# A change to a kernel

A Trainium2 kernel in raw Bass. Each change is traced through the code before it is run; then its result is given, and at the end why.

## The inputs

From the reference program:

~~~python
D_MODEL = 2048
BATCH = 1
SEQ = 256
DEPTH = 1
DEC_BATCH = 8
DEC_SEQ = 8
PAST_LEN = 2048
PAGE_SIZE = 128
SSM_WIDTH = 1024
SSM_GROUP_SIZE = 16
SSM_GROUPS = SSM_WIDTH // SSM_GROUP_SIZE
SSM_STATE = 64
DT_MIN = 0.001
DT_MAX = 0.1
HEAD_DIM = 128
HEADS_PER_GROUP = 4
WINDOWS = (128, 512, 2048)
DILATIONS = (1, 4, 16)
N_DIL_GROUPS = len(WINDOWS)
N_ATTN_HEADS = N_DIL_GROUPS * HEADS_PER_GROUP
QKV_WIDTH = N_ATTN_HEADS * HEAD_DIM
ATTN_OUT_WIDTH = HEADS_PER_GROUP * HEAD_DIM
ATTN_Q_BLOCK = 128
IN_SPLITS = (SSM_WIDTH, SSM_WIDTH + QKV_WIDTH, SSM_WIDTH + 2 * QKV_WIDTH,
             SSM_WIDTH + 3 * QKV_WIDTH, SSM_WIDTH + 3 * QKV_WIDTH + D_MODEL)
IN_WIDTH = SSM_WIDTH + 3 * QKV_WIDTH + 2 * D_MODEL
PEER_HEADS = 8
PEER_N_KEYS = 128
PEER_EXPERTS = PEER_N_KEYS ** 2
PEER_TOPK = 16
PEER_HALF_DIM = 128
PEER_QUERY_DIM = 2 * PEER_HALF_DIM
PEER_TOKEN_BLOCK = 128
DEEPNORM_ALPHA = (2.0 * DEPTH) ** 0.25
DEEPNORM_BETA = (8.0 * DEPTH) ** -0.25
LN_EPS = 1e-5
~~~

The reference program's inputs, by name, type and shape:

~~~text
x_prompt: float32 [1, 256, 2048]
x_sample: float32 [8, 8, 2048]
cache_kv_w128: float32 [8, 128, 2, 4, 128]
cache_kv_w512: float32 [8, 512, 2, 4, 128]
cache_kv_w2048: float32 [8, 2048, 2, 4, 128]
state_ssm: float32 [8, 64, 64, 2]
w_in: float32 [2048, 9728]
ssm_log_dt: float32 [64]
ssm_a_re: float32 [64, 64]
ssm_a_im: float32 [64, 64]
ssm_b_re: float32 [64, 64, 16]
ssm_b_im: float32 [64, 64, 16]
ssm_c_re: float32 [64, 16, 64]
ssm_c_im: float32 [64, 16, 64]
ssm_d: float32 [1024]
ssm_w_glu: float32 [1024, 1024]
w_branch_ssm: float32 [1024, 2048]
w_branch_attn: float32 [512, 2048]
w_out: float32 [2048, 2048]
ln1_g: float32 [2048]
ln1_b: float32 [2048]
peer_w_q: float32 [2048, 2048]
peer_sub_keys_1: float32 [128, 128]
peer_sub_keys_2: float32 [128, 128]
peer_u: float32 [16384, 2048]
peer_v: float32 [16384, 2048]
ln2_g: float32 [2048]
ln2_b: float32 [2048]
~~~

## The kernel

This version passes the check below. Parts that the changes do not touch are left out, as marked.

~~~python
from contextlib import ExitStack, contextmanager
import numpy as np
import concourse.bass as bass
from concourse import mybir
F32 = mybir.dt.float32
I32 = mybir.dt.int32
U32 = mybir.dt.uint32
ALU = mybir.AluOpType
ACT = mybir.ActivationFunctionType
AX = mybir.AxisListType
P = 128
D = 2048
KT = D // P
SEQ = 256
NB, NS = 8, 8
SAMPLE = NB * NS
T = SEQ + SAMPLE
PT = SEQ // P
HALF = D // 2
WS = 1024
QUADS = WS // P
STILES = 64 * 64 // P
PER_QUAD = STILES // QUADS
NFIN = 1 + NB
HD = 128
NG, NJ = 3, 4
WINDOWS, DILS = (128, 512, 2048), (1, 4, 16)
NHEAD = NG * NJ
QKV_TILES = 3 * NHEAD
CLASSES = (1, 4, NS)
CBLK = sum(CLASSES)
PAIRS = NJ // 2
LANES = 4
SPLIT = 5
CPARTS = ((0, 4), (4, 7), (7, 10), (10, CBLK))
CRING = len(CPARTS)
CSTEPS = NB // 2
CACHE_W = LANES * 4 * P
SUBS = 2 * len(CPARTS) * CSTEPS
FAR = 1.0e30
PH, PK, PTOP = 8, 128, 16
EXPERTS = PH * PTOP
HEADS = PT * PH
H_DVE = 3
H_ACT = KT - H_DVE
PAIRED = PH // 2
EA = PAIRED * PTOP
LAG = 2
AHEAD = 24
ROWS = HEADS * PTOP
DIAGS = 4
URING, VRING = 4, 8
VA = 4
ALPHA = 2.0 ** 0.25
EPS = 1e-5
NEG = -3.0e38
ROUND = 1.5 * 2.0 ** 23
TWO_PI_HI = 6.28125
TWO_PI_LO = 2.0 * float(np.pi) - TWO_PI_HI
PI_SAFE = 3.1415925
RING = 4
WSLOT = KT * P
PER_HEAD = 3 * NG
N_PRE = 8
N_SSM = N_PRE + 3 * QUADS
SSM_ORDER = [("u", 0)]
for _q in range(QUADS):
    SSM_ORDER += [("head", 2 * _q)] + ([("u", _q + 1)] if _q + 1 < QUADS else []) + [("head", 2 * _q + 1)]
SSM_AT = {t: n for n, t in enumerate(SSM_ORDER)}
assert N_PRE + len(SSM_ORDER) == N_SSM
FILL = 4
O_FILL = N_PRE + 2 * QUADS
N_X = QUADS + QKV_TILES
N_GLU = N_X + QUADS // 2
A_GS, A_GA, A_BS = 0, KT, 2 * KT
A_BA = A_BS + QUADS
A_OUT = A_BA + NJ
A_Q = A_OUT + KT
A_ALL = A_Q + KT
N_B = N_GLU + A_ALL
N_MERGE = N_B + 3 * KT
N_OUT = N_MERGE + KT
N_ALL = N_OUT + KT
assert N_GLU % RING == 0 and A_ALL % RING == 0
_R, _U = list(range(RING)), list(range(RING, 2 * RING))
HOME = (_U[:2] + _R) * 5 + _U[:2]
HOME += _U[2:] + _R + _U[:2] + _R
HOME += (_U + _R) * ((A_ALL - A_OUT) // (2 * RING))
assert len(HOME) == A_ALL and HOME[-RING:] == _R
BEFORE = [max((b for b in range(c) if HOME[b] == HOME[c]), default=None) for c in range(A_ALL)]
TURN = [HOME[:c].count(HOME[c]) + (N_GLU // RING if HOME[c] < RING else 0) + 1 for c in range(A_ALL)]
RING_USES = N_GLU // RING + HOME.count(0)
assert all(HOME.count(k) == HOME.count(0) for k in _R)
LAST_IN = [max(c for c in range(A_ALL) if HOME[c] == k) for k in range(2 * RING)]
SLOTS_B = 2 * KT
A_PRE = 6
QPARTS = KT // 2
A_DOTS = [4] * 4 + [3] * 12 + [2] * 3 + [0] * 13
# ... lines 99 to 105 stand in the diff
assert U_TO[-1] == EA and V_WIDE < V_TO[-1] + N_ADDS <= EA
assert min(i for i in range(SLOTS_B) if V_TO[i] > V_WIDE) > min(i for i in range(SLOTS_B) if U_TO[i] == EA)
LATE = 6
TOP_1, TOP_2 = 4, 16
HEAD_DOTTED = [next(i for i in range(SLOTS_B) if U_TO[i] >= (h + 1) * PTOP) for h in range(PAIRED)]
assert all(V_TO[i] <= PTOP * sum(d < i for d in HEAD_DOTTED) for i in range(SLOTS_B))
FILLS = N_X - N_SSM
HEAD_EVAC = [max(N_SSM, N_SSM - O_FILL + PER_HEAD * (j + 1)) for j in range(NJ)]
assert HEAD_EVAC[PAIRS - 1] == N_SSM and HEAD_EVAC[-1] == N_X
SLOTS = 12
assert FILLS == SLOTS
GATES_AT = {0: (0,), 1: (1,), 3: (2,), 5: (3,), 6: (4,), 7: (5,), 8: (6, 7)}
class Chain:
    def __init__(self, eng, sem):
        self.eng, self.sem, self.done, self.base, self.i, self.per = eng, sem, 0, 0, None, 0
    def link(self, ins):
        self.done += 1
        ins.then_inc(self.sem, 1)
        if self.i is None:
            self.eng.wait_ge(self.sem, self.done)
        else:
            self.eng.wait_ge(self.sem, self.i * self.per + self.done)
    @contextmanager
    def loop(self, steps, per):
        base = self.done
        with self.eng.Fori(0, steps) as i:
            self.i, self.per = i, per
            yield i
        assert self.done - base == per, (self.done - base, per)
        self.i, self.done = None, base + steps * per
class Region:
    def __init__(self, arena, lo, hi):
        self.arena, self.at, self.hi = arena, lo, hi
    def take(self, *shape):
        n = int(np.prod(shape))
        lo = self.at
        self.at += n + n % 2
        assert self.at <= self.hi, (self.at, self.hi, shape)
        v = self.arena[:, lo:lo + n]
        if len(shape) > 1:
            c = "abcd"[:len(shape)]
            v = v.rearrange(f"p ({' '.join(c)}) -> p {' '.join(c)}", **dict(zip(c[1:], shape[1:])))
        return v
def spread(ap, dim, n):
    shape = list(ap.shape)
    return ap.unsqueeze(dim).to_broadcast(shape[:dim] + [n] + shape[dim:])
def layer_kernel(nc, A, O):
    with ExitStack() as ctx:
        COLS = 53200
        arena = ctx.enter_context(nc.sbuf_tensor("arena", [P, COLS], F32))
        ps = ctx.enter_context(nc.psum_tensor("ps", [P, 8, 512], F32))
        def sem(name):
# ... lines 158 to 164 stand in the diff
        lo_g = r.at
        gT = r.take(QUADS, T)
        lo_a = r.at
        r = Region(arena, lo_a, COLS)
        rot = r.take(2, STILES, SEQ)
        hi_rot = r.at
        mag = r.take(STILES)
        fre_z, fim_z = (r.take(STILES + PER_QUAD) for _ in range(2))
        fre, fim = fre_z[:, 0:STILES], fim_z[:, 0:STILES]
        h0m = r.take(STILES, 2, NB)
        rotx = r.take(2, 2, T)
        magx = r.take(2, T)
        mask = r.take(T)
        lo_m = r.at
        m1 = r.take(2, T)
        m2 = r.take(2, T)
        gw = r.take(2, T)
        hs = r.take(2, 2, T)
        hi_m = r.at
        uq = r.take(2, T)
        ypre = r.take(T)
        braw = r.take(2, P)
        craw = r.take(2, P)
        bbq = r.take(2, P)
        btq = r.take(2, P)
        ccq = r.take(2, P)
        dskip = r.take(QUADS)
        lo_fin = COLS - STILES * 2 * NFIN
        assert r.at <= lo_fin
        fin = Region(arena, lo_fin, COLS).take(STILES, 2, NFIN)
        r = Region(arena, lo_qkv + 8 * T, lo_g)
        half = r.take(2, STILES, SEQ // 2)
        r = Region(arena, lo_m, hi_m)
        s_h0 = r.take(STILES, 2, NB)
        s_dt, s_are, s_aim, s_x, s_n, s_r, s_u, s_sin, s_cos, s_br, s_bi, s_den, s_p, s_q = (
            r.take(STILES) for _ in range(14))
        r = Region(arena, lo_a, hi_rot)
        cache = r.take(CRING, CACHE_W)
        lo_qz = r.at
        qz0 = [r.take(NB * 40) for _ in range(2)]
        qz1 = [r.take(NB * 136) for _ in range(2)]
        qz2 = [r.take(SAMPLE * 33) for _ in range(2)]
        hi_qz = r.at
        pt0 = r.take(NG, P)
        pt1 = r.take(NG * PT, P)
        r = Region(arena, hi_rot, COLS)
        so = r.take(QUADS, T)
        dist = r.take(NG, SEQ)
        dist_c = r.take(NG, P)
        dist_n = r.take(NG, SAMPLE)
        slopes = r.take(NJ, NG)
        slopes_s = r.take(PAIRS, NG)
        vtok = r.take(PT, NG, P)
        vnew = r.take(NG, P)
        s0 = r.take(NG, P)
        sc = r.take(NG, P)
        sn = r.take(NG, SAMPLE)
        scn = arena[:, r.at - NG * (P + SAMPLE):r.at]
        st = r.take(3, 4)
        sig = r.take(2, T)
        s1 = r.take(NG, SEQ)
        ptc = r.take(NG, P)
        ptn = r.take(NG, SAMPLE)
        osamp = r.take(P)
        assert r.at <= lo_fin
        def at(lo, *shape):
            return Region(arena, lo, COLS).take(*shape)
        segs = [lo_qkv + (PER_HEAD * j + 1) * T for j in range(NJ)]
        ub = [at(lo, D) for lo in segs]
        diag = at(segs[0] + D, DIAGS, P)
        qh = at(segs[1] + D, 2, SEQ)
        r = Region(arena, segs[2] + D, segs[2] + 8 * T)
        k12 = r.take(2, PK)
        adiag = r.take(P)
        joined = r.take(P)
        r = Region(arena, segs[3] + D, segs[3] + 8 * T)
        pairs = r.take(SAMPLE)
        onesm = r.take(P)
        iota = r.take(PTOP)
        ln1 = r.take(2, KT)
        lo_v = lo_a
        lo_acc = lo_v + (VA - 1) * D
        lo_h = lo_acc + D
        lo_m = lo_h + D
# ... lines 249 to 255 stand in the diff
        def v_home(e):
            return (ub if v_in_u(e) else vb)[e % VA]
        U_EXTRA = sum(v_in_u(e) for e in range(EA)) // URING
        r = Region(arena, lo_v, lo_acc)
        y_a, h_a = r.take(HALF), r.take(HALF)
        hT_a = r.take(KT, SAMPLE)
        q_a = r.take(HALF)
        qT_a = r.take(2 * PAIRED, P)
        x_a = r.take(HALF)
        r = Region(arena, lo_acc, lo_m)
        sig_a = r.take(2, HALF)
        prod_a = r.take(2, HALF)
        r = Region(arena, lo_m, lo_gg)
        m_a = r.take(HALF)
        mT_a = r.take(KT, SAMPLE)
# ... lines 271 to 280 stand in the diff
        htok = [at(hi_rot, D), at(lo_gg, D)]
        lo_sx = hi_rot + QUADS * T
        sx = at(lo_sx, PT, 2 * PH, PK)
        sx_a = at(lo_sx, 2 * PAIRED, PK)
        rest = at(lo_sx, HALF)
        r = Region(arena, lo_sx + HALF, lo_sx + D)
        var, rv, rs, nt = (r.take(SEQ) for _ in range(4))
        r = Region(arena, lo_sx + PT * 2 * PH * PK, COLS)
        v16 = r.take(2, PTOP)
        i16 = r.take(2, PTOP)
        if16 = r.take(2, PTOP)
        t16 = r.take(PTOP)
        p16 = r.take(PTOP)
        ab = r.take(2, PTOP)
        abf = r.take(2, PTOP)
        e12 = r.take(2, PTOP)
        gsum = r.take(PAIRED)
        gsum_b, ginv = r.take(HEADS), r.take(1)
        oh = r.take(2, PTOP, PTOP)
        cand = r.take(PTOP, PTOP)
        sc2 = r.take(2, PK)
        eidx = r.take(PT, EXPERTS)
        gate = r.take(PT, EXPERTS)
        idxs = r.take(2, 2, 8)
        act_ = r.take(2 * PTOP)
        gel = r.take(HEADS, PTOP)
        wgt = r.take(PTOP)
        eidx_a, gate_a, act_a, gel_a, wgt_a = (r.take(EA) for _ in range(5))
        bns = r.take(4, 6)
        bna = r.take(2)
        bnx = r.take(2)
        lnr = r.take(4)
        wsem = [sem(f"weights_{k}") for k in range(RING)]
        csem = wsem + [sem(f"chunks_{k}") for k in range(RING)]
        chunk_at = [ring[:, k, :] for k in range(RING)] + ub
        first_stored = sem("first_heads_stored")
        used = sem("tile_multiplied")
        evac = sem("tile_evacuated")
        x_in = [sem(f"x_in_{c}") for c in range(4)]
        small_in = sem("ssm_small_in")
        dvc, poc = sem("dve_chain"), sem("pool_chain")
        su_dt, su_trig, su_rot, su_act = sem("dt"), sem("trig"), sem("tables"), sem("setup_act")
        su_arg = sem("trig_args")
        idx_ready = sem("expert_indices")
        b_in, c_in = sem("b_in"), sem("c_in")
        bb_ready, bt_done, bt_ready = sem("b_scaled"), sem("b_transposed"), sem("b_staged")
        cc_ready = sem("c_staged")
        bu_ready, bu_free = sem("bu_ready"), sem("bu_free")
        rotx_ready, magx_ready = sem("rotx_ready"), sem("magx_ready")
        h_ready, y_done, fin_done = sem("h_ready"), sem("y_done"), sem("final_copied")
        ypre_ready, g_ready = sem("ypre_ready"), sem("gelu_ready")
        stored = sem("outputs_stored")
        sig_ready, so_ready, glu_done = sem("glu_sigmoid"), sem("s5_out"), sem("glu_multiplied")
        att_in = sem("attention_constants")
        cache_in = [sem(f"cache_in_{k}") for k in range(CRING)]
        cache_used = sem("cache_used")
        qz_zero, qs_ready, qz_ready = sem("qz_zero"), sem("qs"), sem("qz")
        vt_done, vt_ready = sem("v_transposed"), sem("v_token_major")
        sc0_done, sc1_done = sem("scores_0"), sem("scores_1")
        mx, ex = sem("softmax_max"), sem("softmax_exp")
        p_ready = sem("probabilities")
        pt_done, pt_ready = sem("p_transposed"), sem("p_staged")
        o_done, o_ready = sem("attended"), sem("attention_out")
        os_ready = sem("sample_attention_staged")
        sg_ready, merged = sem("gates_sigmoid"), sem("merged")
        ln_in = sem("ln1_in")
        resid, mean_done, cent, sq_ready, var_done = (
            sem("residual"), sem("mean"), sem("centred"), sem("squared"), sem("variance"))
        rv_ready, rs_ready, nrm, h_done = sem("rv"), sem("rsqrt"), sem("normed"), sem("h_feature")
        h_rest = sem("h_last_features")
        qh_ready, psc_done, sx_ready = sem("query_staged"), sem("subkey_scores"), sem("scores_out")
        a_in, a_sig, a_m = sem("sample_in"), sem("sample_gates"), sem("sample_merged")
        a_t, a_tr, a_h, packed = (
            sem("sample_transposed"), sem("sample_staged"), sem("sample_h"), sem("sample_h_packed"))
        a_q, a_sxd, a_sx = sem("sample_queries"), sem("sample_subkeys"), sem("sample_scores")
        stat_in, stat_done = sem("half_statistics"), sem("statistics_joined")
        a_sq, a_rt = sem("sample_variance"), sem("sample_rsqrt")
        a_idx, a_gelu, a_summed = sem("sample_indices"), sem("sample_gelu"), sem("sample_summed")
        ua_used, va_used, a_f, ya_ready = (
            sem("sample_u_used"), sem("sample_v_used"), sem("sample_f"), sem("sample_y"))
        ht_done, ht_ready = sem("h_transposed"), sem("h_token_major")
        peer_in = sem("peer_small_in")
        gd_ready, ge_ready = sem("gate_diff"), sem("gate_exp")
        usem = [sem(f"u_rows_{k}") for k in range(URING)]
        vsem = [sem(f"v_rows_{k}") for k in range(VRING)]
# ... lines 366 to 377 left out
        def _(sp):
# ... lines 379 to 393 left out
            for n in range(RING, N_PRE):
                sp.wait_ge(used, n - RING + 1)
# ... lines 396 to 401 left out
            for m, (kind, x) in enumerate(SSM_ORDER):
                sp.wait_ge(used, N_PRE + m - RING + 1)
# ... lines 404 to 413 left out
            for n in range(N_SSM, N_SSM + RING - 1):
                sp.wait_ge(used, n - RING + 1)
# ... lines 416 to 424 left out
            for n in range(N_SSM + RING - 1, N_GLU):
                sp.wait_ge(used, n - RING + 1)
# ... lines 427 to 432 left out
            def chunks(lo, hi):
                for c in range(lo, hi):
                    k = HOME[c]
                    if BEFORE[c] is not None:
                        sp.wait_ge(used, N_GLU + BEFORE[c] + 1)
                    elif k < RING:
                        sp.wait_ge(used, N_GLU - RING + k + 1)
# ... lines 440 to 446 left out
            def stream(lo, hi):
                assert (hi - lo) % RING == 0 and lo % RING == 0
                with sp.Fori(0, (hi - lo) // RING) as i:
                    for k in range(RING):
                        sp.wait_ge(used, i * RING + (lo - RING + k + 1))
# ... lines 452 to 464 left out
            for hh in range(2):
                for c in range(2):
                    sp.dma_start(htok_a[hh * SAMPLE:(hh + 1) * SAMPLE, c * HALF:(c + 1) * HALF],
                                 h_a[c * SAMPLE:(c + 1) * SAMPLE, :]).then_inc(packed, 16)
            chunks(A_Q + 2 * RING, A_ALL)
            for n in range(N_B, N_MERGE):
                sp.wait_ge(used, n - RING + 1)
# ... lines 472 to 476 left out
            stream(N_OUT + RING, N_ALL)
            sp.wait_ge(used, N_ALL)
            sp.dma_start(ln2_rows, A["ln2"]).then_inc(l2_in, 16)
            sp.wait_ge(ya_ready, 1)
            for c in range(2):
                sp.dma_start(O["y"][SEQ:T, c * HALF:(c + 1) * HALF],
                             yt_a[c * SAMPLE:(c + 1) * SAMPLE, :]).then_inc(y_out, 16)
            for a in range(PT):
                for c in range(2):
                    sp.wait_ge(y_ready, 2 * a + c + 1)
                    sp.dma_start(O["y"][a * P:(a + 1) * P, c * HALF:(c + 1) * HALF],
                                 yt[:, c * HALF:(c + 1) * HALF]).then_inc(y_out, 16)
            sp.wait_ge(y_out, (2 + 2 * PT) * 16)
        @block.tensor
        def _(pe):
            for s, n in ((y_done, 2), (psc_done, 2), (v_used2, VRING), (bt_done, 1), (bu_ready, 1)):
# ... lines 493 to 497 left out
            for n in range(N_PRE):
# ... lines 499 to 506 left out
                ins.then_inc(used, 1)
            def tile(kind, x, parts=(0, 1)):
# ... lines 509 to 516 left out
                if 1 in parts:
                    ins.then_inc(used, 1)
# ... lines 519 to 563 left out
            def heads_tile(f, parts=(0, 1)):
# ... lines 565 to 570 left out
                if 1 in parts:
                    ins.then_inc(used, 1)
            def gate_tile(m):
# ... lines 574 to 582 left out
                matmuls(ps[:, 7, 0:T], lambda t: s[:, t, :], lambda t: gT[:, t, :],
                        QUADS).then_inc(used if m % 2 else glu_done, 1)
# ... lines 585 to 590 left out
            def values_transposed(p, hh):
# ... lines 592 to 597 left out
                for a in range(PT):
# ... lines 599 to 623 left out
            def window(lane, b, g, c):
                hh, half = lane // 2, lane % 2
                z, wide, at = ((qz0, 160, 32 * b), (qz1, 544, 128 * b + 32 * c), (qz2, 1056, 32 * (NS * b + c)))[g]
                return z[hh][:, half * wide + at:half * wide + at + 32]
            def cached(p, n, lo):
# ... lines 629 to 632 left out
                for blk in range(c0, c1):
                    g = 0 if blk == 0 else 1 if blk < SPLIT else 2
                    c = blk - (0, 1, SPLIT)[g]
                    at = lo + (g * P if lo == 0 else 0)
                    for lane in range(LANES):
                        ins = pe.matmul(ps[32 * lane:32 * lane + 32, 6, at:at + P], window(lane, b, g, c),
# ... lines 639 to 647 left out
            def probabilities_transposed(p, hh):
# ... lines 649 to 654 left out
                for g in range(NG):
                    for a in range(PT):
                        t = g * PT + a
# ... lines 658 to 660 left out
            def attended(p, hh):
# ... lines 662 to 666 left out
                for t in range(NG * PT):
                    ins = pe.matmul(ps[:, 0, P:SEQ], vtok[:, t % PT, t // PT, :], pt1[:, t, :],
                                    start=False, stop=(t == NG * PT - 1), skip_group_check=True)
# ... lines 670 to 688 left out
            def halves(bank, lhs, chunk, first):
                for b in range(2):
                    for c in range(2):
                        ins = pe.matmul(ps[c * SAMPLE:(c + 1) * SAMPLE, bank + b, :], lhs,
                                        chunk[:, c * HALF + b * 512:c * HALF + (b + 1) * 512],
                                        start=first, stop=True, skip_group_check=True)
                return ins
            def sample_product(n, steps, bank, lhs, first=0):
                for t in range(first, steps):
                    k = HOME[n + t]
                    pe.wait_ge(csem[k], 16 * TURN[n + t])
                    halves(bank, lhs(t), chunk_at[k], t == 0).then_inc(used, 1)
# ... lines 701 to 764 left out
            def query_chunk(t):
                b, k = t // QPARTS, HOME[A_Q + t]
                pe.wait_ge(csem[k], 16 * TURN[A_Q + t])
                for kk in range(2):
                    row = 2 * (t % QPARTS) + kk
                    for c in range(2):
                        at = (2 * kk + c) * 512
                        ins = pe.matmul(ps[c * SAMPLE:(c + 1) * SAMPLE, 6 + b, :], hT_a[:, row, :],
                                        chunk_at[k][:, at:at + 512], start=(row == 0), stop=True, skip_group_check=True)
                ins.then_inc(used, 1)
# ... lines 775 to 795 left out
            def merge_tile(i, k):
                p = 4 * (k % 2)
                def at(t):
                    n = 3 * k + t
                    pe.wait_ge(wsem[n % RING], i * (3 * 16) + 16 * (RING_USES + n // RING + 1))
                    return slot(n % RING)
                s = at(0)
                pe.wait_ge(merged, i * 4 + (k + 1))
                matmuls(ps[:, p, 0:SEQ], lambda t: s[:, t, :], lambda t: xT[:, t, 0:SEQ], KT).then_inc(used, 1)
                s = at(1)
                matmuls(ps[:, p + 1, 0:SEQ], lambda t: s[:, t, :], lambda t: xT[:, t, 0:SEQ], KT).then_inc(used, 1)
                s = at(2)
                matmuls(ps[:, p + 2, 0:SEQ], lambda t: s[:, t, :], lambda t: so[:, t, 0:SEQ], QUADS)
                matmuls(ps[:, p + 3, 0:SEQ], lambda t: s[:, QUADS + t, :], lambda t: qkv[:, PER_HEAD * t, 0:SEQ],
                        NJ).then_inc(used, 1)
# ... lines 811 to 819 left out
            for t in range(KT):
# ... lines 821 to 823 left out
                matmuls(ps[:, k, 0:SEQ], lambda u: slot(k)[:, u, :], lambda u: mT[:, u, :], KT).then_inc(used, 1)
# ... lines 825 to 834 left out
            def h_turned(q):
                for a in range(PT):
                    n = PT * q + a
# ... lines 838 to 842 left out
                    ins.then_inc(ht_done, 1)
# ... lines 844 to 848 left out
            def subkey_scores(i, k):
# ... lines 850 to 852 left out
                for a in range(PT):
                    ins = pe.matmul(ps[:, 2 + p, a * PK:(a + 1) * PK], qh[:, p, a * P:(a + 1) * P],
                                    k12[:, p, :], start=(a == 0), stop=(a == PT - 1), skip_group_check=True)
                ins.then_inc(psc_done, 1)
            def query_tile(k):
                pe.wait_ge(wsem[k % RING], 16 * (RING_USES + (N_OUT - N_B + k) // RING + 1))
                pe.wait_ge(qh_ready, k + 1)
                matmuls(ps[:, k % 2, 0:SEQ], lambda t: slot(k % RING)[:, t, :], lambda t: xT[:, t, 0:SEQ],
                        KT).then_inc(used, 1)
# ... lines 862 to 870 left out
            pe.wait_ge(ht_ready, 4 * PT)
# ... lines 872 to 874 left out
            for a in range(PT):
# ... lines 876 to 884 left out
                if a == 0:
                    pe.wait_ge(l2_in, 16)
                    pe.wait_ge(one_set, 1)
                    for q in range(8):
                        if q >= 2:
                            pe.wait_ge(l2_ready, q - 1)
                        pe.matmul(ps[:, 6 + q % 2, :], one_row, ln2_rows[:, q * 512:(q + 1) * 512],
                                  start=True, stop=True).then_inc(l2_spread, 1)
                def head(h, first, blocks):
                    for e in range(PTOP):
                        n = first + e
                        v = e % VRING
                        pe.wait_ge(vsem[v], h * (16 * PTOP // VRING) + (16 * (n // VRING + 1) + (16 * (EA // VA - U_EXTRA) if v < VA else 0)))
# ... lines 898 to 910 left out
                else:
# ... lines 912 to 915 left out
                    pe.wait_ge(quarter_used, VRING + LAG * PTOP)
# ... lines 917 to 921 left out
        def _(act):
# ... lines 923 to 933 left out
            for n in range(N_PRE):
                act.wait_ge(used, n + 1)
# ... lines 936 to 946 left out
            def stage_u(q):
                act.wait_ge(used, N_PRE + SSM_AT["u", q] + 1)
                act.wait_ge(ypre_ready, q)
                evacuate(uq[:, q % 2], SSM_AT["u", q] % 2)
            def stage_head(x):
                m = SSM_AT["head", x]
                act.wait_ge(used, N_PRE + m + 1)
# ... lines 954 to 977 left out
            def heads_tile(f):
                act.wait_ge(used, N_SSM + f + 1)
                evacuate(qkv[:, O_FILL + f, :], 7)
            def gate_tile(m):
                if m % 2 == 0:
                    act.wait_ge(glu_done, m // 2 + 1)
                else:
                    act.wait_ge(used, N_X + m // 2 + 1)
# ... lines 986 to 998 left out
            def stage_values(p, hh):
# ... lines 1000 to 1002 left out
                act.activation(vtok.rearrange("p a g d -> p a (g d)"), ps[:, 0:PT, 0:NG * P], ACT.Copy)
# ... lines 1004 to 1055 left out
            for g in range(2):
                act.wait_ge(used, N_GLU + (A_GA, A_BS)[g])
# ... lines 1058 to 1072 left out
            for b in range(2):
                act.wait_ge(used, N_GLU + A_Q + (b + 1) * QPARTS)
# ... lines 1075 to 1085 left out
            for i in range(KT):
                act.wait_ge(used, N_B + 3 * i + 2)
# ... lines 1088 to 1108 left out
            def stage_h(q):
                for a in range(PT):
                    n = PT * q + a
                    act.wait_ge(ht_done, n + 1)
# ... lines 1113 to 1115 left out
            for k in range(KT):
                p = k % 2
                act.wait_ge(used, N_OUT + k + 1)
# ... lines 1119 to 1121 left out
                act.activation(sx[:, :, k, :],
                               ps[:, 2 + p, 0:PT * PK].rearrange("p (a k) -> p a k", a=PT), ACT.Copy).then_inc(sx_ready, 1)
# ... lines 1124 to 1127 left out
            def head_gelu(h):
# ... lines 1129 to 1131 left out
                act.wait_ge(u_used, (h + 1) * PTOP + URING)
# ... lines 1133 to 1151 left out
        def _(pool):
# ... lines 1153 to 1185 left out
                    m, k = p * SUBS + n, n % CRING
                    if m >= CRING:
                        pool.wait_ge(cache_used, m - CRING + 1)
                    src = A[f"cache_{k}"][m // CRING]
                    pool.dma_start(cache[:, k, 0:src.shape[1]], src).then_inc(cache_in[k], 16)
            pool.wait_ge(fin_done, STILES + 2)
            caches(0, 0, 2)
            pool.wait_ge(att_in, 5 * 16)
            caches(0, 2, CRING)
            pool.wait_ge(qz_zero, 1)
            for p in range(PAIRS):
                for hh in range(2):
                    j = 2 * p + hh
                    pool.wait_ge(qs_ready, j + 1)
                    if p:
                        pool.wait_ge(cache_used, p * SUBS)
                    ins = spread_sample(hh, *(qkv[:, j * PER_HEAD + g, SEQ:T] for g in range(NG)))
                ins.then_inc(qz_ready, 1)
                caches(p, CRING, SUBS // 2 + CRING)
                pool.wait_ge(pt_ready, 5 * p + 5)
                for hh in range(2):
                    ins = spread_sample(hh, *(ptc[:, g, hh * SAMPLE:(hh + 1) * SAMPLE] for g in range(NG)))
                ins.then_inc(qz_ready, 1)
                caches(p, SUBS // 2 + CRING, SUBS)
                if p + 1 < PAIRS:
                    caches(p + 1, 0, CRING)
            def v_landed(e):
                return (usem if v_in_u(e) else vsem)[e % VA]
            def sample_rows(table, e, buf, sem_):
                off = bass.IndirectOffsetOnAxis(eidx_a[:, e:e + 1].bitcast(I32), 0)
                pool.indirect_dma_start(buf, None, A[table], off).then_inc(sem_, 16)
            def sample_u(e):
                pool.wait_ge(a_idx, e // PTOP + 1)
                if e >= URING:
                    pool.wait_ge(ua_used, e - URING + 1)
                sample_rows("peer_u", e, ub[e % URING], usem[e % URING])
            def sample_v(e):
                if e == 0:
                    pool.wait_ge(a_sx, 2)
                if e < V_WIDE:
                    if e >= VA:
                        pool.wait_ge(va_used, e - VA + 1)
                elif e < V_WIDE + URING:
                    pool.wait_ge(ua_used, EA)
                else:
                    pool.wait_ge(va_used, e - VA - URING + 1)
                sample_rows("peer_v", e, v_home(e), v_landed(e))
            pool.wait_ge(first_stored, PAIRS * 16)
            pool.wait_ge(stored, (NJ - PAIRS + 1) * 16)
            for k in range(URING):
                pool.wait_ge(used, N_GLU + LAST_IN[RING + k] + 1)
            for e in range(A_PRE + URING):
                sample_u(e)
            for e in range(VA):
                sample_v(e)
            for i in range(SLOTS_B):
                for e in range(max(A_PRE + URING, U_FROM[i]), U_TO[i]):
                    sample_u(e)
                for e in range(max(VA, V_FROM[i]), V_TO[i]):
                    sample_v(e)
            columns = eidx.rearrange("p a e -> p (a e)")
            def prompt_rows(table, n, buf, sem_):
                off = bass.IndirectOffsetOnAxis(columns[:, n:n + 1].bitcast(I32), 0)
                pool.indirect_dma_start(buf, None, A[table], off).then_inc(sem_, 16)
            def u_row(n):
                if n % PTOP == 0:
                    pool.wait_ge(idx_ready, n // PTOP + 1)
                pool.wait_ge(u_used, n + 1)
                prompt_rows("peer_u", n, ub[n % URING], usem[n % URING])
            def v_row(n):
                pool.wait_ge(v_used2, n + 1)
                last = n - (HEADS - LAG) * PTOP
                if last >= VRING:
                    pool.wait_ge(quarter_used, last + 1)
                prompt_rows("peer_v", n, vb[n % VRING], vsem[n % VRING])
            for e in range(V_TO[-1], EA):
                sample_v(e)
            for n in range(URING):
                pool.wait_ge(va_used, EA - 2 * URING + n + 1)
                u_row(n)
# ... lines 1266 to 1282 stand in the diff
                if n >= VRING:
                    v_row(n)
        @block.vector
        def _(dve):
            for s, n in ((bu_free, 2), (h_ready, 2), (merged, 2), (resid, RING), (u_used, URING),
                         (ypre_ready, 1), (dg_ready, 1)):
                dve.sem_inc(s, n)
            chain = Chain(dve, dvc)
            link = chain.link
            TT, TS, STT = dve.tensor_tensor, dve.tensor_scalar, dve.scalar_tensor_tensor
            dve.wait_ge(su_dt, 1)
            TT(s_u, s_are, s_dt, ALU.mult).then_inc(su_arg, 1)
            link(TT(s_x, s_aim, s_dt, ALU.mult))
            link(TS(s_n, s_x, 1.0 / (2.0 * float(np.pi)), ROUND, ALU.mult, ALU.add))
            link(TS(s_n, s_n, -ROUND, None, ALU.add))
            link(STT(s_r, s_n, -TWO_PI_HI, s_x, ALU.mult, ALU.add))
            link(STT(s_r, s_n, -TWO_PI_LO, s_r, ALU.mult, ALU.add))
            link(TS(s_r, s_r, PI_SAFE, -PI_SAFE, ALU.min, ALU.max))
            link(STT(s_p, s_r, -1.0, s_r, ALU.mult, ALU.max))
            TS(s_p, s_p, -1.0, float(np.pi) / 2, ALU.mult, ALU.add).then_inc(su_arg, 1)
            dve.memset(fre_z[:, STILES:], 0.0)
            dve.memset(fim_z[:, STILES:], 0.0)
            link(TT(s_den, s_are, s_are, ALU.mult))
            link(TT(s_q, s_aim, s_aim, ALU.mult))
            link(TT(s_den, s_den, s_q, ALU.add))
            link(dve.reciprocal(s_den, s_den))
            dve.wait_ge(su_act, 1)
            link(TT(h0m.rearrange("p s c b -> p s (c b)"), s_h0.rearrange("p s c b -> p s (c b)"),
                    spread(mag, 2, 2 * NB), ALU.mult))
            dve.wait_ge(su_trig, 1)
            TT(s_br, mag, s_cos, ALU.mult)
            link(TT(s_bi, mag, s_sin, ALU.mult))
            link(TS(s_br, s_br, -1.0, None, ALU.add))
            TT(fre, s_br, s_are, ALU.mult)
            TT(fim, s_bi, s_are, ALU.mult)
            TT(s_q, s_bi, s_aim, ALU.mult)
            link(TT(s_n, s_br, s_aim, ALU.mult))
            TT(fre, fre, s_q, ALU.add)
            link(TT(fim, fim, s_n, ALU.subtract))
            TT(fre, fre, s_den, ALU.mult)
            link(TT(fim, fim, s_den, ALU.mult))
            dve.tensor_copy(rot[:, 0, :, 0], s_cos)
            link(dve.tensor_copy(rot[:, 1, :, 0], s_sin))
            n = 1
            while n < SEQ:
                c, s = rot[:, 0, :, 0:n], rot[:, 1, :, 0:n]
                cn = rot[:, 0, :, n - 1:n].to_broadcast([P, STILES, n])
                sn_ = rot[:, 1, :, n - 1:n].to_broadcast([P, STILES, n])
                a_, b_ = half[:, 0, :, 0:n], half[:, 1, :, 0:n]
                TT(a_, c, cn, ALU.mult)
                link(TT(b_, s, sn_, ALU.mult))
                link(TT(rot[:, 0, :, n:2 * n], a_, b_, ALU.subtract))
                TT(a_, c, sn_, ALU.mult)
                link(TT(b_, s, cn, ALU.mult))
                link(TT(rot[:, 1, :, n:2 * n], a_, b_, ALU.add))
                n *= 2
            dve.sem_inc(su_rot, 1)
            def states(i, j):
                p = j % 2
                s = i * PER_QUAD + j
                bu = ps[:, 2 + 2 * p:4 + 2 * p, 0:T]
                cos, sin = spread(rotx[:, p, 0, :], 1, 2), spread(rotx[:, p, 1, :], 1, 2)
                dve.wait_ge(bu_ready, i * PER_QUAD + (j + 2))
                dve.wait_ge(rotx_ready, i * PER_QUAD + (j + 1))
                dve.wait_ge(h_ready, i * PER_QUAD + (j + 2))
                TT(m1, bu, cos, ALU.mult)
                TT(m2, bu, sin, ALU.mult).then_inc(bu_free, 1)
                dve.wait_ge(bu_free, i * PER_QUAD + (j + 3))
                TT(gw[:, 0, :], m1[:, 0, :], m2[:, 1, :], ALU.add)
                link(TT(gw[:, 1, :], m1[:, 1, :], m2[:, 0, :], ALU.subtract))
                starts = gw[:, :, SEQ:T:NS]
                link(TT(starts, starts, h0m[:, s], ALU.add))
                dve.wait_ge(magx_ready, i * PER_QUAD + (j + 1))
                for c in range(2):
                    ins = dve.tensor_tensor_scan(m1[:, c, :], magx[:, p, :], gw[:, c, :], 0.0, ALU.mult, ALU.add)
                link(ins)
                TT(m2, m1, cos, ALU.mult)
                link(TT(gw, m1, sin, ALU.mult))
                dve.wait_ge(y_done, i * PER_QUAD + (j + 1))
                dve.wait_ge(fin_done, i * PER_QUAD + (j + 1))
# ... lines 1363 to 1393 left out
            dve.memset(arena[:, lo_qz:hi_qz], 0.0).then_inc(qz_zero, 1)
# ... lines 1395 to 1481 left out
            dve.wait_ge(used, N_GLU + A_OUT)
# ... lines 1483 to 1486 left out
            dve.wait_ge(used, N_GLU + A_Q)
# ... lines 1488 to 1543 left out
            def sample_dot(e):
                k = e % URING
                if e == 0:
                    dve.wait_ge(packed, 4 * 16)
                dve.wait_ge(usem[k], 16 * (e // URING + 1))
                dve.tensor_tensor_reduce(ub[k], ub[k], htok_a, 1.0, 0.0, ALU.mult, ALU.add,
                                         act_a[:, e:e + 1]).then_inc(ua_used, 1)
            def sample_add(e):
# ... lines 1552 to 1555 left out
                k = e % VA
                if v_in_u(e):
                    dve.wait_ge(usem[k], 16 * (EA // URING + (e - V_WIDE) // (2 * URING) + 1))
                elif e >= V_WIDE:
                    dve.wait_ge(vsem[k], 16 * (V_WIDE // VA + (e - V_WIDE) // (2 * VA) + 1))
                else:
                    dve.wait_ge(vsem[k], 16 * (e // VA + 1))
# ... lines 1563 to 1583 left out
            for i in range(KT):
                p = i % 2
                dve.wait_ge(sg_ready, i + 1)
                dve.wait_ge(used, N_B + 3 * i + 3)
# ... lines 1588 to 1590 left out
            for i in range(KT):
                dve.wait_ge(used, N_MERGE + i + 1)
# ... lines 1593 to 1616 left out
            def dot(n):
                k = n % URING
                if n % PTOP == 0 and n >= 2 * PTOP:
                    dve.wait_ge(gelu_ready, n // PTOP - 1)
                dve.wait_ge(usem[k], 16 * ((EA + n) // URING + U_EXTRA + 1))
# ... lines 1622 to 1630 left out
            def diagonal(n):
                dve.wait_ge(v_used2, n + 1 + VRING - DIAGS)
                e = n % PTOP
                TS(diag[:, n % DIAGS, :], ident, wgt[:, e:e + 1], None, ALU.mult).then_inc(dg_ready, 1)
            def add_quarter(n):
                v, e = n % VRING, n % PTOP
                dve.wait_ge(vsem[v], 16 * (n // VRING + 1) + (16 * (EA // VA - U_EXTRA) if v < VA else 0))
                dve.wait_ge(quarter_used, n - (HEADS - LAG) * PTOP + VRING)
                lo = 512 if n < ROWS - PTOP else 0
                STT(rest[:, lo:], vb[v][:, HALF + lo:], wgt[:, e:e + 1], rest[:, lo:], ALU.mult,
# ... lines 1641 to 1649 left out
            dve.wait_ge(ht_ready, 4 * PT)
# ... lines 1651 to 1654 left out
            for n in range(TOP_1, TOP_2):
# ... lines 1656 to 1658 left out
            for n in range(TOP_2, AHEAD):
                dot(n)
            dve.wait_ge(sx_ready, KT + 2)
            dve.memset(one_row, 1.0).then_inc(one_set, 1)
            def second_norm(a):
                f = ps[:, 4 * a:4 * a + 4, :]
                dve.wait_ge(v_used2, VRING + EXPERTS * (a + 1))
# ... lines 1666 to 1674 left out
                y4, g4 = (v.rearrange("p (q n) -> p q n", q=4) for v in (yt, g2))
# ... lines 1676 to 1678 left out
                for c in range(2):
                    one = slice(c * HALF, (c + 1) * HALF)
                    STT(yt[:, one], yt[:, one], lnr[:, 1:2], b2[:, one], ALU.mult, ALU.add).then_inc(y_ready, 1)
            sample_f = ps[:, 4:6, :]
            for h in range(HEADS):
# ... lines 1684 to 1686 left out
                if h == HEADS - LAG:
                    dve.wait_ge(idx_ready, HEADS)
                    dve.memset(rest, 0.0).then_inc(quarter_used, VRING)
                if h > HEADS - LAG:
                    dve.wait_ge(quarter_used, (h - (HEADS - LAG)) * PTOP + VRING)
                weights(h)
                for e in range(PTOP):
# ... lines 1694 to 1701 left out
                    if h == PH - 1 and e == 4:
                        dve.wait_ge(l2_ready, 8)
                        half_norm(2, sample_f, [(slice(c * SAMPLE, (c + 1) * SAMPLE), *(
                            v[:, c * HALF:(c + 1) * HALF] for v in (g2, b2))) for c in range(2)],
                            6, yt_a).then_inc(ya_ready, 1)
# ... lines 1707 to 1713 left out
def constants():
# ... lines 1715 to 1734 left out
    return {
        "ident": np.eye(P, dtype=f), "ones": np.full((P, P), 1.0 / D, f), "mask": mask.astype(f),
# ... lines 1737 to 1742 left out
def lay_out(x):
    tok = np.concatenate([x["x_prompt"].reshape(SEQ, D), x["x_sample"].reshape(SAMPLE, D)])
# ... lines 1745 to 1760 left out
    rows = (x["w_in"][:, lo:lo + D], x["w_in"][:, lo + D:], x["w_branch_ssm"], x["w_branch_attn"], x["w_out"], w_q)
# ... lines 1762 to 1788 left out
    def half_rows(a):
        return a.reshape(-1, 2, HALF).transpose(1, 0, 2).reshape(-1, HALF)
    out["x_halves"] = half_rows(x["x_sample"].reshape(SAMPLE, D))
# ... lines 1792 to 1797 left out
OUTS = {"y": (T, D), "kv": (P, 2 * NHEAD, T), "ssm": (P, STILES, 2, NFIN)}
def kernel(**inputs):
# ... lines 1800 to 1812 left out
    return (y[:SEQ][None], y[SEQ:].reshape(NB, NS, D), *prompt, ssm[:1], *sample, ssm[1:])
~~~

## The check

Each version is built for the chip and then run in the instruction-level simulator with its race detector on. The run must end, and the outputs must be finite and agree with the reference within bounds. A version can fail by a data race, a semaphore race, a deadlock, NaN or inf, wrong values, a read of memory that it has not written, or a refusal by the build. The simulator fills memory that was never written with NaN and refuses most reads of bytes that still belong to an earlier tile.

## Change 1, to the kernel above

~~~diff
--- before.py
+++ after.py
@@ -99,7 +99,7 @@
 A_ADDS = [0, 0, 0, 1] + [2] * 12 + [1] * 3 + [2, 2, 1] * 3 + [2, 1] + [1, 0]
 N_ADDS = 2
 V_WIDE = EA - 6 * URING
-V_EARLY = VA + 2
+V_RING = VA + 2
 U_TO = [A_PRE + sum(A_DOTS[:i + 1]) for i in range(SLOTS_B)]
 V_TO = [sum(A_ADDS[:i + 1]) for i in range(SLOTS_B)]
 U_FROM, V_FROM = [A_PRE] + U_TO[:-1], [0] + V_TO[:-1]
@@ -158,7 +158,9 @@
             return ctx.enter_context(nc.semaphore(name))
         r = Region(arena, 0, COLS)
         xT = r.take(KT, T)
+        lo_ring = r.at
         ring = r.take(RING, WSLOT)
+        hi_ring = r.at
         ident = r.take(P)
         lo_qkv = r.at
         qkv = r.take(QKV_TILES, T)
@@ -249,7 +251,7 @@
         lo_gg = lo_m + 2 * D
         assert lo_gg + D == hi_rot
         vb = [at(lo_g, D)] + [at(lo_v + k * D, D) for k in range(VA - 1)] + [
-            at(lo_m, D), at(lo_m + D, D), at(0, D), at(D, D)]
+            at(lo_m, D), at(lo_m + D, D), at(lo_ring, D), at(lo_ring + D, D)]
         acc_a, htok_a = at(lo_acc, D), at(lo_h, D)
         def v_in_u(e):
             return e >= V_WIDE and (e - V_WIDE) // URING % 2 == 0
@@ -271,10 +273,10 @@
         g1_a, b1_a = r.take(HALF), r.take(HALF)
         mT = at(lo_m, KT, SEQ)
         sq = mT
-        yt, yt_a = at(2 * D, D), at(3 * D, HALF)
+        yt, yt_a = at(0, D), at(D, HALF)
         g2, b2 = at(lo_acc, D), at(lo_h, D)
-        r = Region(arena, (VRING - VA) * D, lo_qkv)
-        ln2_rows, one_row = r.take(2 * D)[0:1], r.take(P)[0:1]
+        ln2_rows = Region(arena, lo_ring + 2 * D, hi_ring).take(2 * D)[0:1]
+        one_row = Region(arena, D + HALF, lo_ring).take(P)[0:1]
         r = Region(arena, lo_gg, hi_rot)
         gsg = r.take(2, 2, SEQ)
         gp = r.take(2, 2, SEQ)
@@ -1266,17 +1268,18 @@
             for n in range(VA):
                 pool.wait_ge(va_used, EA - VA + n + 1)
                 v_row(n)
-            for n in range(URING, TOP_2 + URING):
+            for n in range(URING, TOP_2):
                 u_row(n)
             pool.wait_ge(var_done, 1)
-            for n in range(VA, V_EARLY):
+            for n in range(VA, V_RING):
+                v_row(n)
+            for n in range(TOP_2, TOP_2 + URING):
+                u_row(n)
+            for n in range(V_RING, VRING):
+                pool.wait_ge(used, N_ALL - RING + n - V_RING + 1)
                 v_row(n)
             for n in range(TOP_2 + URING, AHEAD):
                 u_row(n)
-            pool.wait_ge(used, N_ALL)
-            pool.wait_ge(ht_done, 4 * PT)
-            for n in range(V_EARLY, VRING):
-                v_row(n)
             for n in range(ROWS):
                 if n + AHEAD < ROWS:
                     u_row(n + AHEAD)
~~~

### Trace

1. The hunks in order.
   - `V_EARLY` becomes `V_RING`, still VA + 2 = 6.
   - `lo_ring` and `hi_ring` record the bounds of `ring`.
   - `vb[6]` and `vb[7]` move from columns 0 and D to the start of `ring`.
   - `yt`, `yt_a` and `one_row` move into `xT`. `ln2_rows` moves to `lo_ring + 2 * D`.
   - The pool queue issues u rows 4..15, `var_done`, v rows 4 and 5, u rows 16..19, v rows 6 and 7 each behind its own `used` wait, then u rows 20..23. The waits on `used >= N_ALL` and `ht_done >= 4 * PT` go.

2. Columns. `xT` takes 16*320 = 5120, so `lo_ring` = 5120. `ring` takes 4*2048 = 8192, so `hi_ring` = 13312, where `ident` starts.
   - Slots begin at 5120, 7168, 9216 and 11264.
   - `vb[6]` is 5120..7168, exactly slot 0. `vb[7]` is 7168..9216, exactly slot 1.
   - `ln2_rows` is 9216..13312, slots 2 and 3, and the `take` assert meets 13312 with equality.
   - `yt` is 0..2048, `yt_a` 2048..3072, `one_row` 3072..3200, all below 5120.
   - No two of the moved buffers overlap, and `ident` is untouched. Nothing grows, so no space sum is needed.

3. Can v row 6 overwrite a weight tile still in use? Slot 0 is last read by query tile k = 12 through `slot(k % RING)`, with `.then_inc(used, 1)`.
   - N_GLU and A_ALL are multiples of 4 by assert; 48 and 16 follow, so N_OUT is a multiple of 4 and tile k sits in slot k % 4.
   - After tile 12, `used` is N_OUT + 13 = N_ALL - 3. For n = 6 the wait is `N_ALL - RING + 0 + 1` = N_ALL - 3. They match.
   - For n = 7 the wait is N_ALL - 2; tile 13 in slot 1 leaves N_OUT + 14 = N_ALL - 2. They match.
   - The Trainium skill's TensorE page states that matmuls start and complete in program order, so the count covers every earlier reader.

4. Could the weight stream write slot 0 or 1 again later? `stream(N_OUT + RING, N_ALL)` has 12 tiles, three trips. The first trip loads k = 4..7, the middle one 8..11, the last 12..15. Tile 12 is the last for slot 0, tile 13 for slot 1. The tensor queue waited on `wsem` for each load before its matmul, so the load has landed before `used` rises. The later `ln2_rows` load waits for `used >= N_ALL` and lands only in slots 2 and 3, whose last tiles are 14 and 15. Both slots are free then.

5. Does dropping `ht_done` expose `xT` to the row loads? The old buffers at columns 0..4096 lay over h, which the query tiles read and which the transposes in `h_turned` presumably read too; that body is left out. The new v buffers hold no `xT` byte, so the reason for that wait moved to the writers of `yt`, `yt_a` and `one_row`.

6. Those writers are on the vector queue. It runs `dve.wait_ge(ht_ready, 4 * PT)`, then the early dots, then `dve.wait_ge(sx_ready, KT + 2)`, and then `dve.memset(one_row, 1.0).then_inc(one_set, 1)`.
   - `ht_ready` comes from staging on the scalar queue after `ht_done`, so all 8 transposes have been read by then.
   - `sx_ready` rises once per subkey score copy, k = 0..15. The starting 2 would be a preset, like the printed preset 2 of `psc_done`; that line is left out. The total of KT + 2 is unchanged and then means all 16 copies.
   - Copy 15 follows `psc_done`, which follows the staged query 15, which follows tile 15's read of `xT`.
   - So `one_row` is written after the last read of `xT`. `yt_a` is written later on the same queue, at h = 7, e = 4, and `yt` after `v_used2 >= VRING + EXPERTS * (a + 1)`.

7. Are the moved buffers written before they are read? The tensor queue waits `l2_in` 16 and `one_set` 1 before `pe.matmul(..., one_row, ln2_rows[...])`. Both operands start at partition 0 and are one row deep, in SBUF. The store of `yt` waits `y_ready`, that of `yt_a` waits `ya_ready`. `vb[6]` and `vb[7]` are read behind `vsem[6]` and `vsem[7]`, whose increments keep their count and order. Sample rows use `vb[e % VA]`, indices 0..3, so they never touch the new homes.

8. v rows 4 and 5 go into `lo_m` and `lo_m + D`, the bytes of `mT` and `sq`. They still follow `var_done`, and `v_used2` starts at 8, so n + 1 = 5 and 6 pass. Their protection is as printed before; moving them ahead of u rows 16..19 removes no wait in front of them.

9. Can the new order deadlock? The vector queue's dots need u rows, and the pool queue now blocks on `used` N_ALL - 3 and N_ALL - 2 before issuing rows 20..23.
   - Dots 0..15 use rows 0..15, all issued before `var_done`; that semaphore belongs to the first norm, before h exists and hence before any prompt dot.
   - Row 16 needs `idx_ready` 2 and `u_used` 17, that is dots 0..12 with the preset of 4. Row 19 needs dots 0..15. Those rows have been issued.
   - Dots 16..19 then run. Dot 20 waits for row 20, which waits for query tile 13.
   - Query tile k waits for `wsem` and `qh_ready`. Weights come from the sync queue, which waits for `used` only; the staging of queries and scores is on the scalar queue behind `used` and `psc_done`.
   - None of the printed lines of the query phase waits on a prompt dot. Some scalar lines there are left out, but the old code already had the vector queue finish dots 16..23 before it could take `sx_ready`, and `head_gelu` stands after the query loop.
   - No cycle shows.

10. Counts in the pool loops. u rows: 0..3, 4..15, 16..19, 20..23, so 24 = AHEAD, each once and ascending, and the main loop resumes at n + 24. v rows: 0..3, 4..5, 6..7, then `n >= VRING` from 8. `usem` and `vsem` totals are unchanged. `used` is only counted up, so a wait at N_ALL - 3 is a plain threshold. No printed line still uses the old name `V_EARLY`.

11. Weighing. The riskiest new access is the pool load of v row 6 into ring slot 0 while query tiles 13..15 are still running; `pool.wait_ge(used, N_ALL - RING + n - V_RING + 1)` gives exactly the count left by slot 0's last reader. Next is `one_row` inside `xT`, closed by `sx_ready, KT + 2` and `ht_ready, 4 * PT`. What remains open includes left-out scalar lines in the query loop. The forecast is that the version passes.

Verdict before the run: it passes the check (chance of passing: 90 in 100).

### Result

The version passed the check.

## Why change 1 passed

A near version failed with a data race:

~~~text
RaceCondition: Single-core race (core 0)
WRITE(arena) without proper synchronization with prior op READ(arena) which is PE instruction #3550, but this WRITE is only synchronized with PE instructions through #3511. The current op is SDMA packets on SWDGE queue 0 (qPoolDynamic) engines 0,1,2,3,4,5,6,7,8,9,10,11,12,13,14,15 (#218 on engine 0).
Prior Instruction I-4192 :  PE Matmult wait:S[query_staged]>=16 out=[dt.float32@ps_set+512:[[4096, 128], [1, 256]]] in=[dt.float32@arena_set:[[53200, 128], [1, 256]], dt.float32@arena_set+11264:[[53200, 128], [1, 128]]] start_tensor_calc=True stop_tensor_calc=False tile_size=(128, 128) tile_position=(0, 0) 
[cut]
~~~

From that version to this one:

~~~diff
--- before.py
+++ after.py
@@ -159,5 +159,7 @@
         r = Region(arena, 0, COLS)
         xT = r.take(KT, T)
+        lo_ring = r.at
         ring = r.take(RING, WSLOT)
+        hi_ring = r.at
         ident = r.take(P)
         lo_qkv = r.at
@@ -250,5 +252,5 @@
         assert lo_gg + D == hi_rot
         vb = [at(lo_g, D)] + [at(lo_v + k * D, D) for k in range(VA - 1)] + [
-            at(lo_m, D), at(lo_m + D, D), at(0, D), at(D, D)]
+            at(lo_m, D), at(lo_m + D, D), at(lo_ring, D), at(lo_ring + D, D)]
         acc_a, htok_a = at(lo_acc, D), at(lo_h, D)
         def v_in_u(e):
@@ -272,8 +274,8 @@
         mT = at(lo_m, KT, SEQ)
         sq = mT
-        yt, yt_a = at(2 * D, D), at(3 * D, HALF)
+        yt, yt_a = at(0, D), at(D, HALF)
         g2, b2 = at(lo_acc, D), at(lo_h, D)
-        r = Region(arena, (VRING - VA) * D, lo_qkv)
-        ln2_rows, one_row = r.take(2 * D)[0:1], r.take(P)[0:1]
+        ln2_rows = Region(arena, lo_ring + 2 * D, hi_ring).take(2 * D)[0:1]
+        one_row = Region(arena, D + HALF, lo_ring).take(P)[0:1]
         r = Region(arena, lo_gg, hi_rot)
         gsg = r.take(2, 2, SEQ)
@@ -1279,5 +1281,4 @@
             for n in range(TOP_2 + URING, AHEAD):
                 u_row(n)
-            pool.wait_ge(ht_done, 4 * PT)
             for n in range(ROWS):
                 if n + AHEAD < ROWS:
~~~

The place most likely to break is the early load of v rows 6 and 7 while query tiles still run. Each row waits for `used` at N_ALL - 3 or N_ALL - 2, which only says that query tile 12 or 13 has finished. Their target is now `at(lo_ring, D), at(lo_ring + D, D)`, columns 5120..7168 and 7168..9216: exactly ring slots 0 and 1, whose last readers are tiles 12 and 13. The TensorE page states that matmuls complete in program order, so each count covers every earlier reader of its slot.

The near version left those rows at `at(0, D), at(D, D)`, inside `xT`, which every query tile streams up to tile 15. The message's Matmult waits for `query_staged` >= 16, so k = 15. It reads its moving operand from column 0 and its weights from 11264 = 5120 + 3 * 2048, slot 3. The write is a Pool-queue DMA synchronised with PE only through #3511, before #3550. It is not named, but row 6 is likely: its columns 0..2048 hold those bytes, and row 7's do not.

The rule, from the message and the code: a `used` count frees only what the counted tiles read last. In the kernel before the change, `pool.wait_ge(used, N_ALL)` protected `xT`.

The trace in hindsight. Steps 2 to 4 decided it: the new homes are exactly slots 0 and 1, and N_ALL - 3 and N_ALL - 2 are the counts their last readers leave. Step 5 correctly saw that the new rows hold no `xT` byte, which is what the near version's message turns on. One clause of step 8 is false: the move does remove waits in front of v rows 4 and 5. Before the change u rows 16..19 stood ahead of them on the pool queue, so the waits of those rows on `idx_ready` 2 and `u_used` 17..20 held them back too; `var_done` is the guard that stays. Step 7 leaves out that some sample v rows go to `ub` through `v_in_u`, which does not change its conclusion. The printed code contradicts no other step. Steps 5, 6, 8 and 9 rested partly on left-out lines: what `h_turned` reads, the extra 2 in `sx_ready`, the reader of `sq`, and the scalar queue in the query loop. The pass settles these doubts for the simulator; a run on the chip is not run.

To carry over. When a DMA is allowed to start on a per-tile count instead of the full count, check that its target bytes are read last by the tiles counted: a ring slot qualifies, an operand shared by all tiles does not.
